# A change to a kernel

A Trainium2 kernel in raw Bass. Each change is traced through the code before it is run; then its result is given, and at the end why.

## The inputs

From the reference program:

~~~python
D_MODEL = 1024
BATCH = 1
SEQ = 256
DEPTH = 1
HEAD_DIM_A = 64
N_HEADS_A = 8
WIDTH_A = N_HEADS_A * HEAD_DIM_A
DILATED_BRANCHES = ((128, 1), (512, 4), (2048, 16))
N_HEADS_B = 8
QK_NOPE_DIM = 64
QK_ROPE_DIM = 32
V_HEAD_DIM = 64
QK_HEAD_DIM_B = QK_NOPE_DIM + QK_ROPE_DIM
Q_LORA_RANK = 768
KV_LORA_RANK = 256
WIDTH_B = N_HEADS_B * V_HEAD_DIM
ROPE_THETA = 10000.0
MIX_WIDTH = WIDTH_A + WIDTH_B
D_FF = 4 * D_MODEL
REL_BUCKETS = 32
REL_MAX_DIST = 2048
Q_BLOCK = 128
EPS = 1e-6
IN_SPLITS = (WIDTH_A, WIDTH_A, WIDTH_A, Q_LORA_RANK, KV_LORA_RANK, QK_ROPE_DIM)
IN_WIDTH = sum(IN_SPLITS)
DEPTH_2 = 2
PLE_DIM = 256
N_HEADS = 16
HEAD_DIM = 64
ATT_DIM = N_HEADS * HEAD_DIM
NSA_KV_HEADS = 4
NSA_KV_DIM = NSA_KV_HEADS * HEAD_DIM
CMP_BLOCK = 32
CMP_STRIDE = 16
CMP_HIDDEN = 256
SEL_BLOCK = 64
SEL_TOPN = 16
WINDOW = 512
NSA_Q_BLOCK = 64
NSA_PROJ = ATT_DIM + 6 * NSA_KV_DIM + 3 * N_HEADS
MOBA_KV_HEADS = 4
MOBA_KV_DIM = MOBA_KV_HEADS * HEAD_DIM
MOBA_BLOCK = 256
def setup_inputs(seed=0):
    out = dict(first_inputs(seed))
    for name, value in second_inputs(seed + 1).items():
        if name != "x":
            out[name + "_2"] = value
    return out
def setup_inputs(seed=0):
    import zlib
    import numpy as np
    out = dict(_drawn_inputs(seed))
    spreads = {}
    factors = {'qnorm_a_g': 4.199,
     'knorm_a_g': 4.011,
     'cq_norm_g': 5.852,
     'ckv_norm_g': 3.437,
     'qnorm_b_g': 3.586,
     'knorm_b_g': 3.232,
     'ln_ple_2': 5.016,
     'a_q_norm_2': 6.274,
     'a_k_norm_2': 4.851,
     'a_ck_pos_2': 7.173,
     'kv_norm_2': 3.31,
     'k_norm_shared_2': 5.31,
     'b_q_norm_2': 5.324,
     'moe_b_group_2': 6.15,
     'moe_b_expert_2': 3.996}
    for name, (base, spread) in spreads.items():
        noise = np.random.default_rng([zlib.crc32(name.encode()), seed]).standard_normal(out[name].shape)
        drawn = base * np.exp(spread * noise) if base else spread * noise
        out[name] = jnp.asarray(drawn.astype(out[name].dtype))
    for name, factor in factors.items():
        out[name] = (out[name] * factor).astype(out[name].dtype)
    return out
~~~

## The kernel

This version passes the check below. Parts that the changes do not touch are left out, as marked.

~~~python
import math
import numpy as np
TOKENS, TILES, P = 256, 2, 128
D_MODEL, KB = 1024, 8
HEADS_A, DIM_A = 8, 64
Q_RANK, KV_RANK, NOPE, ROPE = 768, 256, 64, 32
DIM_B = NOPE + ROPE
IN_WIDTH = 3 * HEADS_A * DIM_A + Q_RANK + KV_RANK + ROPE
NSA_WIDTH = 1024 + 6 * 256 + 48
HEADS, KV_HEADS, DIM = 16, 4, 64
N_CMP, CMP_PAD = 15, 16
EXPERTS, GROUPS, PER_GROUP = 32, 4, 8
SPAN = 384
MASKED = -1e30
EPS = 1e-6
SLOTS, SLOT, PAIRS = 8, 1024, 4
# ... lines 17 to 36 left out
    def put(name, value, rows=P):
        at, width = ROUTE[name]
# ... lines 39 to 63 left out
def constant_table():
    t = np.zeros((P, TABLE_WIDTH), np.float32)
    def put(name, value, rows=P):
        at, width = TABLE[name]
# ... lines 68 to 86 left out
    onehot = (t5_bucket(np.maximum(d, 0))[None] == np.arange(32)[:, None]) & real
# ... lines 88 to 95 left out
def build_program(nc, a, out):
# ... lines 97 to 105 left out
    def sem(name):
        return ctx.enter_context(nc.semaphore(name))
    bank = ctx.enter_context(nc.psum_tensor("bank", [P, 8, 512], F32))
# ... lines 109 to 115 left out
    rows = sb("rows", [P, TILES, D_MODEL])
    second_at = -(-nc.sbuf_base // 32) * 32
    second = sb("second", [P, 2048])
    x_high_at = -(-nc.sbuf_base // 32) * 32
    x_high = sb("x_high", [P, KB, TOKENS], F32R)
    arena_at = -(-nc.sbuf_base // 32) * 32
    arena = sb("arena", [P, 8320])
    work_at = -(-nc.sbuf_base // 32) * 32
# ... lines 124 to 129 left out
    raw = ring[:, 0:RAW * UNIT].rearrange("p (s n) -> p s n", s=RAW)
    weight_parts = nc.alloc_sbuf_tensor_at("weight_parts", [P, PAIRS, 2, SLOT], F32R,
                                           offset=region + SLOTS * SLOT * 4)
# ... lines 133 to 138 stand in the diff
    kv_low = nc.alloc_sbuf_tensor_at("kv_low", [P, KB, TOKENS], F32R, offset=mix_at)
    HIGH, LOW = 0, 1
    value_banks = bank[:, 6:8, :].rearrange("p t (h x d) -> p t h x d", h=4, x=2)
    def const(name, n=P):
        at, width = TABLE[name]
        return table[0:n, at:at + width]
    ident = const("ident")
    proj = arena[:, 0:2 * 2624].rearrange("p (t n) -> p t n", t=TILES)
    qb = arena[:, 5248:6784].rearrange("p (t n) -> p t n", t=TILES)
    kb = arena[:, 6784:8320].rearrange("p (t n) -> p t n", t=TILES)
    kvb = second[:, :].rearrange("p (t n) -> p t n", t=TILES)
# ... lines 150 to 169 left out
    gain_cq, gain_ckv = sb("gain_cq", [P, 6]), sb("gain_ckv", [P, 2])
    head_gain = sb("head_gain", [P, 8])
    gain_bq, gain_bk = sb("gain_bq", [P, DIM_B]), sb("gain_bk", [P, DIM_B])
    pos_rows = sb("pos_rows", [16, 2, P])
    cmp_pos = sb("cmp_pos", [P, 2, 16])
# ... lines 175 to 177 left out
    rel = sb("rel", [32, HEADS_A])
# ... lines 179 to 202 left out
    rope_k = sb("rope_k", [P, TILES, ROPE])
    bias_row = mix[0:HEADS_A, 0, 0:SPAN]
# ... lines 205 to 239 left out
        sem(n) for n in ("ident_loaded", "table_loaded", "small_loaded", "stored"))
# ... lines 241 to 249 left out
    squares_summed, roots_taken, rooted = (sem(n) for n in ("squares_summed", "roots_taken", "rooted"))
    turned, act_turned, dve_turned = sem("turned"), sem("act_turned"), sem("dve_turned")
    lin_made, act_took, dve_took = sem("lin_made"), sem("act_took"), sem("dve_took")
    squared, sums_ready, scale_ready = sem("squared"), sem("sums_ready"), sem("scale_ready")
    dve_step, pool_step, mix_step = sem("dve_step"), sem("pool_step"), sem("mix_step")
    bias_row_made, bias_row_ready = sem("bias_row_made"), sem("bias_row_ready")
    gains_scaled = sem("gains_scaled")
    pos_turned, pos_ready = sem("pos_turned"), sem("pos_ready")
    toep_spread, toep_ready = sem("toep_spread"), sem("toep_ready")
    angle_ready, sines_ready, latent_ready = sem("angle_ready"), sem("sines_ready"), sem("latent_ready")
    dve_scaled, pool_scaled = sem("dve_scaled"), sem("pool_scaled")
    scores_made, biased, probs_made, probs_turned, probT_ready, values_made, mixed = (
        sem(n) for n in ("scores_made", "biased", "probs_made", "probs_turned", "probT_ready", "values_made",
                         "mixed"))
    OPEN = 2
    c_scores, c_scored, c_shifted, c_exped, c_probs, c_turned, cT_ready, c_values, c_taken = (
        sem(n) for n in ("c_scores", "c_scored", "c_shifted", "c_exped", "c_probs", "c_turned", "cT_ready",
                         "c_values", "c_taken"))
# ... lines 268 to 270 left out
        sem(n) for n in ("doubled", "cmp_turned", "blocks_made", "cmp_hid_made", "gelu_done"))
    cmp_out_made, cmp_rows_ready, kc_turned, kcT_ready, gates_ready = (
        sem(n) for n in ("cmp_out_made", "cmp_rows_ready", "kc_turned", "kcT_ready", "gates_ready"))
# ... lines 274 to 277 left out
        sem(n) for n in ("chosen_made", "counted", "counts_ready", "slots_made", "place_made"))
    gathered, sorted_ready, shares_made, steps_ready, masks_ready = (
        sem(n) for n in ("gathered", "sorted_ready", "shares_made", "steps_ready", "masks_ready"))
# ... lines 281 to 288 left out
        sem(n) for n in ("ex_up", "ex_silu", "ex_hid", "ex_turned", "ex_kept", "ex_down", "ex_added"))
    acc_rounded, acc_split, combined = sem("acc_rounded"), sem("acc_split"), sem("combined")
    hid_made, bent, hid_scaled, hid_high, hid_ready, down_made, units_added = (
        sem(n) for n in ("hid_made", "bent", "hid_scaled", "hid_high", "hid_ready", "down_made", "units_added"))
# ... lines 293 to 298 left out
    splits = []
# ... lines 300 to 302 left out
        at = next_place[0]
# ... lines 304 to 314 left out
    def units():
# ... lines 316 to 319 left out
        waits[RAW - 1].append((lin_made, splits[-1]["made"]))
# ... lines 321 to 324 left out
    def expert_units():
# ... lines 326 to 329 left out
        for q in range(2, DEPTH):
            waits[q].append((lin_made, splits[-1]["made"]))
# ... lines 332 to 337 left out
    lins = []
    made = [0]
# ... lines 340 to 352 stand in the diff
                engine = "dve" if kind == "add" or (kind == "copy" and t == 1) else "act"
                took[engine] += 1
                group.append(dict(m=len(lins), width=width, t=t, operand=operand, dest=dest[:, t, c0:c0 + width],
                                  kind=kind, engine=engine, took=took[engine],
                                  scale=norm and norm["parts"][norm_part][3]["scale"][:, t:t + 1],
                                  rooted=norm and norm["rooted"] + norm_part + 1))
                lins.append(group[-1])
            numbers = []
            for kp in range(0, k, 2):
                number = len(splits)
                c = chunk(lambda x: x[:, 0:2 * width].rearrange("p (k n) -> p k n", k=2),
                          w.rearrange("(p k) n -> p k n", k=k)[:, kp:kp + 2, c0:c0 + width], 1,
                          (weights_split, number + 1))
                splits.append(dict(chunk=c, width=width, made=made[0] + TILES, stage=len(unit_at)))
                numbers.append(number)
                for t, job in enumerate(group):
                    job["made"] = made[0] + t + 1
                made[0] += TILES
            for job in group:
                job["splits"] = numbers
            jobs += group
            c0 += width
        return run(jobs)
    def run(jobs):
        for job in jobs:
            job["end"] = jobs[-1]["splits"][-1]
        return jobs
    turns = []
    turn_took = {"act": 0, "dve": 0}
    def turn(source, k, dests):
        jobs = []
        view = source.rearrange("p t (c k) -> p t k c", k=k)
        for j in range(0, k, 2):
            engines = ("act", "dve") if len(dests[0]) == 3 else (("act", "dve")[len(turns) % 2],)
            counts = {}
            for engine in engines:
                turn_took[engine] += 1
                counts[engine] = turn_took[engine]
            jobs.append(dict(m=len(turns), j=j, view=view, dests=dests, counts=counts))
            turns.append(jobs[-1])
        return jobs
    def turn_keys(view, dest, gain):
        counts = {}
        for engine in ("act", "dve"):
# ... lines 397 to 433 left out
    def norm(sources):
# ... lines 435 to 437 left out
        norms.append(n)
        return n
# ... lines 440 to 454 stand in the diff
    qa, ka, vb_q, vb_k = (heads(x, 8, d) for x, d in ((proj[:, :, 0:512], 64), (proj[:, :, 512:1024], 64), (qb, 96),
                                                      (kb, 96)))
    qaT, kaT, qbT, kbT = turned_heads(0, 4, P), turned_pairs(8), turned_heads(16, 8, 96), turned_heads(24, 8, 96)
    t_a = (turn_heads(heads(proj[:, :, 0:512], 4, P), 4, qaT, head_gain[:, 0:1]) +
           turn_pairs(heads(proj[:, :, 512:1024], 4, P), kaT, head_gain[:, 1:2]))
    t_b = turn_heads(vb_q, 8, qbT, None) + turn_heads(vb_k, 8, kbT, None)
    t_mix1 = turn(mix, KB, [(x_high, None, x_low)])
    l_o = linear(a["w_o"], KB, D_MODEL, x_parts, h, "add")
    n_ffn = norm([(h, rows, D_MODEL)])
    t_ffn = turn(h, KB, [(x_high, gains["norm_ffn_g"], x_low)])
# ... lines 465 to 515 left out
    def core(heads_here, at, gate=None, add=False):
        return dict(heads=heads_here, at=at, gate=gate, add=add)
    att_a = attention([core([dict(q=qaT[:, h_ // 2], k=kaT[:, h_ % 2, h_ // 2], v=(proj, 1024 + 64 * h_), bias="toep", head=h_)
# ... lines 519 to 556 left out
    def wait_small(eng):
        eng.wait_ge(small_loaded, 16 * len(small))
    def wait_table(eng):
        eng.wait_ge(table_loaded, 16)
    def act_norm(act, n):
        for i, (src, dest, width, r) in enumerate(n["parts"]):
            for t in range(TILES):
                nc.scalar.activation(dest[:, t, :], src[:, t, :], ACT.Square,
                                     accum_out=r["sum"][:, t:t + 1]).then_inc(squares_summed, 1)
            act.wait_ge(squares_summed, n["sums"] + TILES * (i + 1))
            act_root(act, r)
    def act_norm_squares(act, n):
        (src, dest, width, r), = n["parts"]
# ... lines 570 to 573 left out
    def act_root(act, r):
        nc.scalar.activation(r["root"], r["sum"], ACT.Sqrt, scale=1.0 / r["dim"],
                             bias=eps[0:r["sum"].shape[0], 0:1]).then_inc(roots_taken, 1)
# ... lines 577 to 581 left out
    def dve_root(dve, r, signal=None):
        dve.wait_ge(roots_taken, r["m"] + 1)
        dve_link(dve, nc.vector.reciprocal(r["first"], r["root"]))
        dve_link(dve, nc.vector.tensor_scalar(r["mean"], r["sum"], 1.0 / r["dim"], EPS, ALU.mult, ALU.add))
        dve_link(dve, nc.vector.tensor_tensor(r["tmp"], r["first"], r["first"], ALU.mult))
        dve_link(dve, nc.vector.tensor_tensor(r["mean"], r["tmp"], r["mean"], ALU.mult))
        dve_link(dve, nc.vector.tensor_scalar(r["tmp"], r["mean"], -0.5, 1.5, ALU.mult, ALU.add))
        last = nc.vector.tensor_tensor(r["scale"], r["first"], r["tmp"], ALU.mult)
        if signal is None:
            dve_link(dve, last)
        else:
            last.then_inc(signal, 1)
    def dve_norm(dve, n):
        for i, (src, dest, _, r) in enumerate(n["parts"]):
            dve_root(dve, r, rooted)
# ... lines 597 to 614 left out
    def pe_turn(pe, jobs):
        for j in jobs:
            wait_turn_bank(pe, j)
            b = 4 + j["m"] % 4
            for kk in range(2):
                for t in range(TILES):
                    mm = nc.tensor.transpose(bank[0:j.get("heads", P), b, kk * 256 + t * P:kk * 256 + (t + 1) * P],
                                             j["view"][:, t, j["j"] + kk, :], ident)
            mm.then_inc(turned, 1)
    def take_turn(eng, jobs, engine):
        for j in jobs:
# ... lines 626 to 666 left out
            for d in j["dests"]:
                dest, gain = d[0], d[1]
                if gain is None:
# ... lines 670 to 673 left out
                    elif split:
                        last = nc.vector.tensor_tensor(d[2][:, j["j"]:j["j"] + 2, :], src, to, ALU.subtract)
# ... lines 676 to 678 left out
                for kk in range(2):
# ... lines 680 to 683 left out
                    elif split:
                        last = nc.vector.scalar_tensor_tensor(out=d[2][:, k, :], in0=src, scalar=gain[:, k:k + 1],
# ... lines 686 to 690 left out
        for engine, s in (("act", act_turned), ("dve", dve_turned)):
# ... lines 692 to 694 left out
    def pe_linear(pe, jobs, turned_by=()):
        for group in zip(jobs[0::2], jobs[1::2]):
            for c, number in enumerate(group[0]["splits"]):
                if turned_by and group[0] is jobs[0]:
                    wait_turned(pe, turned_by[c:c + 1])
                pe.wait_ge(weights_split, number + 1)
                for j in group:
                    if c == 0 and j["m"] >= 4:
                        before = lins[j["m"] - 4]
                        pe.wait_ge(took_sem(before["engine"]), before["took"])
                    n = j["width"]
                    at = (j["t"] * P, (j["t"] + 1) * P)
                    for kk in range(2):
                        for i, (x, w) in enumerate(((HIGH, HIGH), (HIGH, LOW), (LOW, HIGH))):
                            mm = nc.tensor.matmul(bank[:, j["m"] % 4, 0:n], j["operand"][x][:, 2 * c + kk, at[0]:at[1]],
                                                  weight_parts[:, number % PAIRS, w, kk * n:(kk + 1) * n],
                                                  start=c == kk == i == 0,
                                                  stop=c == len(j["splits"]) - 1 and kk == 1 and i == 2)
                    mm.then_inc(lin_made, 1)
    def split(eng, number, engine):
# ... lines 715 to 718 left out
        if engine == "act":
            eng.wait_ge(*x["chunk"]["landed"])
            if number >= PAIRS:
                eng.wait_ge(lin_made, splits[number - PAIRS]["made"])
            if x["stage"] and (number < PAIRS or splits[number - PAIRS]["stage"] < x["stage"]):
                eng.wait_ge(*stage_done(x["stage"]))
            nc.scalar.copy(high, raw_weights).then_inc(weights_high, 1)
# ... lines 726 to 728 left out
    def split_first(eng, jobs, engine, lo=0, hi=PAIRS):
        first = jobs[0]["splits"][0]
        for number in range(first + lo, min(first + hi, jobs[0]["end"] + 1)):
            split(eng, number, engine)
    def take_linear(eng, jobs, engine):
        for group in zip(jobs[0::2], jobs[1::2]):
            for number in group[0]["splits"]:
                if number + PAIRS <= group[0]["end"]:
                    split(eng, number + PAIRS, engine)
            for j in group:
                if j["engine"] != engine:
                    continue
                eng.wait_ge(lin_made, j["made"])
                if j["rooted"]:
                    eng.wait_ge(rooted, j["rooted"])
                src = bank[:, j["m"] % 4, 0:j["width"]]
                if j["kind"] == "add":
                    nc.vector.tensor_tensor(j["dest"], j["dest"], src, ALU.add).then_inc(dve_took, 1)
                elif j["kind"] == "gate":
                    nc.scalar.activation(j["dest"], src, ACT.Sigmoid, scale=j["scale"]).then_inc(act_took, 1)
                elif j["rooted"] and engine == "act":
                    nc.scalar.activation(j["dest"], src, ACT.Copy, scale=j["scale"]).then_inc(act_took, 1)
                elif j["rooted"]:
                    nc.vector.tensor_scalar(j["dest"], src, j["scale"], None, ALU.mult).then_inc(dve_took, 1)
                elif engine == "act":
                    nc.scalar.copy(j["dest"], src).then_inc(act_took, 1)
                else:
                    nc.vector.tensor_copy(j["dest"], src).then_inc(dve_took, 1)
    def took_at(job):
        return took_sem(job["engine"]), job["took"]
    def wait_took(eng, jobs):
        for engine in ("act", "dve"):
            n = max((j["took"] for j in jobs if j["engine"] == engine), default=0)
            if n:
                eng.wait_ge(took_sem(engine), n)
    def scale_heads(engine, view, scale, signal):
        n, d = view.shape[2], view.shape[3]
        for t in range(TILES):
            last = engine.tensor_tensor(view[:, t], view[:, t], scale[:, t].unsqueeze(2).to_broadcast([P, n, d]),
                                        ALU.mult)
        last.then_inc(signal, 1)
    def pe_attention(pe, s, compressed=False):
# ... lines 771 to 794 left out
        for j in range(len(here) + 3):
# ... lines 796 to 801 left out
            if compressed and j == len(here):
                pe_turn_compressed(pe)
    flat_mix = mix[:, :, :].rearrange("p t n -> p (t n)")
    def dve_latent_sums(dve):
        dve.wait_ge(squared, 4)
        nc.vector.tensor_reduce(stat[:, 1390:1392], flat_mix[:, 1536:1600].rearrange("p (h d) -> p h d", d=32), AX.X,
                                ALU.add)
        dve_link(dve, nc.vector.tensor_reduce(r_bk["sum"], rows[:, 0, :].rearrange("p (h d) -> p h d", d=64), AX.X,
                                              ALU.add))
        by_tile = r_bk["sum"].rearrange("p (t h) -> p t h", t=TILES)
# ... lines 812 to 818 stand in the diff
                act.wait_ge(probs_turned, n - 3)
            for t, (lo, hi) in enumerate(((0, P), (P, SPAN))):
                at = t * 4 + n % 4
                last = nc.scalar.activation(prob[:, n % 4, lo:hi], logit[:, n % 4, lo:hi], ACT.Exp,
                                            bias=neg_max[:, n % 4, t:t + 1], scale=-1.0,
                                            accum_out=total[:, n // 4 % 2, at:at + 1])
            last.then_inc(probs_made, 1)
        def take_probs(n):
            act.wait_ge(probs_turned, n + 1)
            if n >= 2:
                act.wait_ge(values_made, n - 1)
            nc.scalar.copy(probT[:, n % 2, :], bank[:, 4 + n % 2, 0:SPAN]).then_inc(probT_ready, 1)
        first, count = s["first"], len(s["heads"])
        for j in range(count + 1):
            if j < count:
# ... lines 834 to 847 stand in the diff
                dve.wait_ge(probs_made, n - 3)
            src, to = bank[:, n % 4, 0:SPAN], logit[:, n % 4, :]
            if x["bias"] == "alibi":
                shift, scale = const("dist"), float(alibi_slopes()[x["head"]])
            elif x["bias"] == "toep":
                shift, scale = toep[:, x["head"], ::-1], -DIM_A ** -0.5
            else:
                shift, scale = const("causal"), -DIM_B ** -0.5
            for t, (lo, hi) in enumerate(((0, P), (P, SPAN))):
# ... lines 857 to 860 left out
        def link(ins):
            n_links[0] += 1
            ins.then_inc(mix_step, 1)
            dve.wait_ge(mix_step, n_links[0])
        def mix_core(number, c):
# ... lines 866 to 869 left out
                link(nc.vector.tensor_tensor(share4, share4, gates[:, :, c["at"]:c["at"] + 4, c["gate"]], ALU.mult))
            shares = share4.unsqueeze(3).to_broadcast([P, TILES, 4, 64])
# ... lines 872 to 879 left out
        for j in range(len(here) + 3):
            if j < len(here):
# ... lines 882 to 892 stand in the diff
                dve_weigh_compressed(dve)
    def pe_compressed_scores(pe):
# ... lines 895 to 912 left out
    def act_compressed(act):
        act.wait_ge(c_turned, 1)
        nc.scalar.copy(cT[:, :, :].rearrange("p x n -> p (x n)"), bank[:, 0, :]).then_inc(cT_ready, 1)
# ... lines 916 to 922 left out
    def dve_shift_compressed(dve):
        dve.wait_ge(c_scored, KV_HEADS)
        for t in range(TILES):
            last = nc.vector.tensor_tensor(cl[:, t], cl[:, t], const("neg_slope").unsqueeze(2).to_broadcast(
# ... lines 927 to 932 left out
    def dve_weigh_compressed(dve):
        rows_ = cl[:, :, :, :].rearrange("p t h n -> p (t h) n")
        dve.wait_ge(c_exped, 1)
        for t in range(TILES):
            valid = const("cmp_valid")[:, t * CMP_PAD:(t + 1) * CMP_PAD]
            last = nc.vector.tensor_tensor(cl[:, t], cl[:, t], valid.unsqueeze(1).to_broadcast([P, HEADS, CMP_PAD]),
# ... lines 939 to 963 left out
    def sp_units(sp):
        w_in = a["w_ff1"].rearrange("(p k) (u n) -> p u k n", k=KB, n=P)
        w_down = a["w_ff2"].rearrange("(u p) n -> p u n", p=P)
        def load_in(at, u):
            sp.dma_start(raw[:, at, 0:1024].rearrange("p (k n) -> p k n", k=KB), w_in[:, u]).then_inc(in_landed[at], 16)
# ... lines 969 to 973 left out
        for at in range(RAW):
# ... lines 975 to 997 left out
    def sp_experts(sp, layer):
# ... lines 999 to 1001 left out
        for b in range(BLOCKS):
# ... lines 1003 to 1018 left out
            sp.dma_start(expert_w[:, slot, 2048:3072].unsqueeze(1), low[:, ds(at, 1)]).then_inc(low_landed[slot], 16)
# ... lines 1020 to 1053 left out
    def act_high_in(act, u, i=0):
        act.wait_ge(in_landed[u % RAW], in_landed_at(u) + i * (BODY // RAW * 16))
        nc.scalar.copy(parts[:, u % 2, HIGH, 0:1024], raw[:, u % RAW, 0:1024]).then_inc(in_high, 1)
    def act_high_down(act, u, i=0):
        act.wait_ge(down_landed[u % RAW], down_landed_at(u) + i * (BODY // RAW * 16))
        act.wait_ge(down_made, OPEN + u - 1 + i * BODY)
        nc.scalar.copy(parts[:, u % 2, HIGH, 2048:3072], raw[:, u % RAW, 2048:3072]).then_inc(down_high, 1)
# ... lines 1061 to 1136 left out
        at, width = ROUTE[name]
# ... lines 1138 to 1158 left out
    def act_embed(act, layer, t):
        for half in range(2):
            act.wait_ge(embed_made, 4 * layer + 2 * t + half + 1)
            nc.scalar.copy(ple_y[t][:, half * 512:(half + 1) * 512], bank[:, EMBED_BANKS[t][half], :]).then_inc(
# ... lines 1163 to 1169 left out
        nc.tensor.matmul(bank[:, 2, 0:64], table_of("before"), chosen[:, :, :].rearrange("p t e -> p (t e)"), start=True,
                         stop=False, skip_group_check=True)
# ... lines 1172 to 1240 left out
    def act_experts(act, layer):
# ... lines 1242 to 1244 left out
        def copy_x(b):
# ... lines 1246 to 1248 left out
            nc.scalar.copy(block_high[:, b % 2], sorted_high[:, :, ds(at, P)]).then_inc(ex_copied, 1)
            if b >= 2:
                nc.scalar.copy(block_low[:, b % 2], sorted_low[:, :, ds(at, P)]).then_inc(ex_copied, 1)
# ... lines 1252 to 1255 left out
        nc.scalar.copy(shares[:, :, :].rearrange("p q e -> p (q e)"), bank[:, 6, 0:128]).then_inc(shares_kept, 1)
# ... lines 1257 to 1260 left out
        def round_acc(q):
            act.wait_ge(ex_added, first + EXPERTS + q)
            nc.scalar.copy(acc_high[:, q, :], acc[:, q * D_MODEL:(q + 1) * D_MODEL]).then_inc(acc_rounded, 1)
        def keep(b):
            act.wait_ge(ex_turned, first + b + 1)
            nc.scalar.copy(hidTs[:, b % 2, :], bank[:, 6 + b % 2, 0:P]).then_inc(ex_kept, 1)
# ... lines 1267 to 1280 left out
    def pe_experts(pe, layer):
# ... lines 1282 to 1300 left out
        def turn_hid(b):
# ... lines 1302 to 1306 left out
            nc.tensor.transpose(bank[:, 6 + b % 2, 0:P], hids[:, b % 2, :], ident).then_inc(ex_turned, 1)
# ... lines 1308 to 1394 left out
    def act_route(act, layer):
        act.wait_ge(shifted, layer + 1)
        nc.scalar.activation(rt[:, :, 168:173], rt[:, :, 160:165], ACT.Exp).then_inc(exped, 1)
        act.wait_ge(counted, layer + 1)
        nc.scalar.copy(counts[:, :], bank[0:EXPERTS, 1, 0:1].to_broadcast([EXPERTS, P])).then_inc(counts_ready, 1)
        act.wait_ge(slots_made, layer + 1)
        nc.scalar.copy(bounds[:, :, :].rearrange("p a e -> p (a e)"), bank[:, 1, 64:128]).then_inc(bounds_kept, 1)
# ... lines 1402 to 1404 left out
        def link(ins):
            ins.then_inc(step_link, 1)
            step_links[0] += 1
            pool.wait_ge(step_link, step_links[0])
# ... lines 1409 to 1451 left out
    def dve_route(dve, layer):
        v = nc.vector
        def link(ins):
            dve_link(dve, ins)
# ... lines 1456 to 1479 left out
        link(v.scalar_tensor_tensor(out=second_best, in0=picks[:, 0], scalar=2 * MASKED, in1=allowed, op0=ALU.mult,
                                    op1=ALU.add))
# ... lines 1482 to 1489 left out
        link(v.scalar_tensor_tensor(out=c1(38), in0=c1(172), scalar=1.0, in1=c1(37), op0=ALU.add, op1=ALU.mult))
# ... lines 1491 to 1505 left out
        for t in range(TILES):
            last = v.scalar_tensor_tensor(out=place[:, t, :], in0=table_of("place"), scalar=slot_of[:, 1, t:t + 1],
# ... lines 1508 to 1578 left out
        for wait in c["waits"]:
# ... lines 1580 to 1606 left out
    def _(pool):
        steps = [0]
        def link(ins):
            steps[0] += 1
            ins.then_inc(pool_step, 1)
            pool.wait_ge(pool_step, steps[0])
        g = nc.gpsimd
        cleared_keys = [0]
        def clear_keys(keys):
            for x in range(2):
                lo = 64 - 64 * x
                g.memset(keys[lo:lo + 64, x], 0.0).then_inc(keys_cleared, 1)
                cleared_keys[0] += 1
                pool.wait_ge(keys_cleared, cleared_keys[0])
# ... lines 1621 to 1625 left out
        for dest, src in small:
            pool.dma_start(dest, src, allow_slow_non_contiguous=True).then_inc(small_loaded, 16)
        pool.wait_ge(bias_row_ready, 1)
        pool.dma_start(toep_dram.rearrange("(h n) -> h n", h=HEADS_A), bias_row[:, :]).then_inc(toep_spread, 16)
        pool.wait_ge(toep_spread, 16)
# ... lines 1631 to 1638 stand in the diff
        pool.wait_ge(sines_ready, 2)
        wait_small(pool)
        q4, k4, kv4 = heads(qb, 8, 96), heads(kb, 8, 96), heads(kvb, 8, 128)
        sine, cosine = rope[:, 6], rope[:, 7]
        def turn_rope(t, x1, x2, n):
            cos = cosine[:, t].unsqueeze(1).to_broadcast([P, n, 16])
            sin = sine[:, t].unsqueeze(1).to_broadcast([P, n, 16])
# ... lines 1646 to 1652 left out
        for t in range(TILES):
            link(g.tensor_tensor(q4[:, t], q4[:, t], gain_bq[:, :].unsqueeze(1).to_broadcast([P, 8, DIM_B]), ALU.mult))
            turn_rope(t, q4[:, t, :, NOPE:NOPE + 16], q4[:, t, :, NOPE + 16:DIM_B], 8)
        for t in range(TILES):
            link(g.tensor_tensor(rope_k[:, t, :], proj[:, t, 2560:2592], gain_bk[:, NOPE:DIM_B], ALU.mult))
# ... lines 1658 to 1663 stand in the diff
                                   gain_bk[:, 0:NOPE].unsqueeze(1).to_broadcast([P, 8, NOPE]), ALU.mult)
        link(last)
        pool.wait_ge(scale_ready, 3)
        scale_heads(g, heads(qb, 8, 96), scales(r_bq, 0, 8), pool_scaled)
        scale_heads(g, heads(kb, 8, 96), scales(r_bk, 0, 8), pool_scaled)
# ... lines 1669 to 1671 left out
        for i in range(2):
            for t in range(TILES):
                src = proj[:, t, 1024 + 256 * i:1280 + 256 * i].rearrange("p (g d) -> p g d", d=64)
# ... lines 1675 to 1678 left out
        pool.wait_ge(lin_made, l_nsa[-1]["made"])
        for keys in (nksT, nkwT):
            clear_keys(keys)
        pool.wait_ge(scale_ready, 5)
# ... lines 1683 to 1686 left out
        pool.wait_ge(scale_ready, 6)
        scale_heads(g, mk, scales(r_mk, 0, 4), pool_scaled)
        pool.wait_ge(pool_scaled, 5)
        pool.wait_ge(lin_made, l_q[-1]["made"])
        clear_keys(mkT)
        pool_clear_acc(pool, 1)
        pool_steps(pool, 1)
    @block.tensor
    def _(pe):
        pe.sem_inc(down_made, OPEN)
# ... lines 1697 to 1722 stand in the diff
        pe.wait_ge(probT_ready, att_b["first"])
        pe.wait_ge(mixed, att_b["first"] // 4)
        pe_turn(pe, t_b)
# ... lines 1726 to 1728 left out
        pe_turn(pe, t_mix1)
        pe_linear(pe, l_o, t_mix1)
# ... lines 1731 to 1785 left out
        pe_attention(pe, att_n, compressed=True)
# ... lines 1787 to 1809 left out
    def _(act):
        def squares(dest, src, last=False):
            ins = nc.scalar.activation(dest, src, ACT.Square)
            if last:
                ins.then_inc(squared, 1)
        act.dma_start(table[:, 0:P], a["table"][:, 0:P]).then_inc(ident_loaded, 16)
        act.dma_start(gains["norm_mix_g"][:, :], a["norm_mix_g"].rearrange("(p k) -> p k", k=KB),
                      allow_slow_non_contiguous=True).then_inc(gain_loaded, 16)
        nc.scalar.preload_act_table(ACT.Copy)
# ... lines 1819 to 1860 stand in the diff
        take_turn(act, t_mix1[:2], "act")
        split_first(act, l_o, "act", 1, 2)
        take_turn(act, t_mix1[2:3], "act")
# ... lines 1864 to 1866 left out
        take_linear(act, l_o, "act")
        act.wait_ge(lin_made, l_o[-1]["made"])
# ... lines 1869 to 1883 left out
        act.wait_ge(sums_ready, 4)
# ... lines 1885 to 1894 left out
        act.wait_ge(sums_ready, 5)
# ... lines 1896 to 1900 left out
        for i in range(2):
            act.wait_ge(hid_turned, i + 1)
            nc.scalar.copy(cmp_hid[:, i].rearrange("p c n -> p (c n)"), bank[:, 2 * i + 1, 0:128]).then_inc(hid_kept, 1)
        act.wait_ge(sums_ready, 6)
        act_root(act, r_kc)
        act_attention(act, att_n, compressed=True)
# ... lines 1907 to 1930 left out
        act.wait_ge(sums_ready, 7)
        act_root(act, r_mk)
        for g in range(2):
# ... lines 1934 to 1938 left out
            act.wait_ge(sums_ready, 8 + g)
# ... lines 1940 to 1959 left out
    def _(dve):
        v = nc.vector
        def link(ins):
            dve_link(dve, ins)
        def steepen(r, lo, n):
            by_tile = r["scale"].rearrange("p (t h) -> p t h", t=TILES)
            link(v.tensor_tensor(by_tile, by_tile, const("neg_steep")[:, lo:lo + n].unsqueeze(1).to_broadcast(
                [P, TILES, n]), ALU.mult))
# ... lines 1968 to 1987 stand in the diff
        link(v.tensor_copy(posf[:, :], pos_i[:, :]))
        for t in range(TILES):
            last = v.tensor_scalar(rope[:, 0, t], const("inv_freq"), posf[:, t:t + 1], None, ALU.mult)
# ... lines 1991 to 1998 left out
        for src, part_of, dest in ((0, p1, 2), (2, p2, 3), (3, p3, 2)):
            link(v.scalar_tensor_tensor(out=rope[:, dest], in0=rope[:, 1], scalar=-part_of, in1=rope[:, src],
                                        op0=ALU.mult, op1=ALU.add))
        link(v.tensor_scalar(rope[:, 4], rope[:, 2], 3.1415925, -3.1415925, ALU.min, ALU.max))
# ... lines 2003 to 2028 stand in the diff
        take_turn(dve, t_mix1[:2], "dve")
        split_first(dve, l_o, "dve", 1, 2)
# ... lines 2031 to 2034 left out
        take_linear(dve, l_o, "dve")
# ... lines 2036 to 2052 left out
        v.tensor_reduce(r_nq["sum"], mix[:, :, :].rearrange("p t (h d) -> p (t h) d", d=64), AX.X,
                        ALU.add).then_inc(sums_ready, 1)
        take_linear(dve, l_nsa[6:8], "dve")
        dve_root(dve, r_nq, scale_ready)
        dve.wait_ge(scale_ready, 4)
# ... lines 2058 to 2061 left out
        for i in range(2):
            dve.wait_ge(cmp_turned, i + 1)
            for gr in range(4):
                for half in range(2):
# ... lines 2066 to 2068 left out
                    last = v.tensor_tensor(blocks[i][lo:lo + 64, :, gr, 0:N_CMP], src,
# ... lines 2070 to 2080 left out
        last.then_inc(sums_ready, 1)
# ... lines 2082 to 2087 left out
        v.tensor_reduce(r_kc["sum"], cmp_sq[:, :, :], AX.X, ALU.add).then_inc(sums_ready, 1)
# ... lines 2089 to 2104 left out
        dve_attention(dve, att_n, compressed=True)
# ... lines 2106 to 2129 left out
        v.tensor_reduce(r_mk["sum"], work[:, 0:512].rearrange("p (h d) -> p h d", d=64), AX.X,
                        ALU.add).then_inc(sums_ready, 1)
        take_linear(dve, l_q[0:2], "dve")
        dve_root(dve, r_mk, scale_ready)
        for g in range(2):
# ... lines 2135 to 2137 left out
            v.tensor_reduce(r_mq[g]["sum"], rows[:, g, :].rearrange("p (h d) -> p h d", d=64), AX.X,
                            ALU.add).then_inc(sums_ready, 1)
            dve_root(dve, r_mq[g], scale_ready)
            dve.wait_ge(scale_ready, 7 + g)
# ... lines 2142 to 2170 left out
def kernel(**inputs):
# ... lines 2172 to 2179 left out
    for name, value in given.items():
        arrays[f"in_{name}"] = value
        aps[name] = nc.dram_tensor(f"in_{name}", value.shape, mybir.dt.from_np(value.dtype),
                                   kind="ExternalInput").ap()
# ... lines 2184 to 2187 left out
~~~

## The check

Each version is built for the chip and then run in the instruction-level simulator with its race detector on. The run must end, and the outputs must be finite and agree with the reference within bounds. A version can fail by a data race, a semaphore race, a deadlock, NaN or inf, wrong values, a read of memory that it has not written, or a refusal by the build. The simulator fills memory that was never written with NaN and refuses most reads of bytes that still belong to an earlier tile.

## Change 1, to the kernel above

~~~diff
--- before.py
+++ after.py
@@ -133,6 +133,10 @@
     parts = nc.alloc_sbuf_tensor_at("parts", [P, 2, 2, UNIT], F32R, offset=region + RAW * UNIT * 4)
     turned_x = second[:, :].rearrange("p (k n) -> p k n", k=KB)
     x_low = nc.alloc_sbuf_tensor_at("x_low", [P, KB, TOKENS], F32R, offset=work_at + 4096)
+    cq_high = nc.alloc_sbuf_tensor_at("cq_high", [P, 6, TOKENS], F32R, offset=arena_at + 6784 * 4)
+    cq_low = nc.alloc_sbuf_tensor_at("cq_low", [P, 6, TOKENS], F32R, offset=second_at)
+    ckv_high = nc.alloc_sbuf_tensor_at("ckv_high", [P, 2, TOKENS], F32R, offset=work_at)
+    ckv_low = nc.alloc_sbuf_tensor_at("ckv_low", [P, 2, TOKENS], F32R, offset=work_at + 2048)
     hid_parts = nc.alloc_sbuf_tensor_at("hid_parts", [P, 2, 2, TOKENS], F32R, offset=work_at)
     embed_turned = junk[:, 0:512].rearrange("p (k n) -> p k n", k=2)
     kv_high = nc.alloc_sbuf_tensor_at("kv_high", [P, KB, TOKENS], F32R, offset=second_at)
@@ -340,13 +344,13 @@
     took = {"act": 0, "dve": 0}
     def took_sem(engine):
         return act_took if engine == "act" else dve_took
-    def linear(w, k, n_cols, operand, dest, kind, norm=None, norm_part=0):
+    def linear(w, k, n_cols, operand, dest, kind, norm=None, norm_part=0, at=0):
         jobs = []
         wide = [512] * (n_cols // 512)
         if n_cols % 512:
             rest = n_cols % 512 + (wide.pop() if n_cols % 512 < 256 else 0)
             wide += [rest] if rest <= 512 else [rest // 2, rest - rest // 2]
-        c0 = 0
+        c0 = at
         for width in wide:
             group = []
             for t in range(TILES):
@@ -440,15 +444,17 @@
     n_mix = norm([(h, rows, D_MODEL)])
     t_mix = turn(h, KB, [(x_high, gains["norm_mix_g"], x_low)])
     x_parts = (x_high, x_low)
-    l_in = linear(a["w_in"], KB, IN_WIDTH, x_parts, proj, "copy", n_mix)
+    l_lat = linear(a["w_in"], KB, Q_RANK + KV_RANK + ROPE, x_parts, proj, "copy", n_mix, at=1536)
+    l_qa = linear(a["w_in"], KB, 512, x_parts, proj, "copy", n_mix, at=0)
+    l_ka = linear(a["w_in"], KB, 512, x_parts, proj, "copy", n_mix, at=512)
     n_lat = norm([(proj[:, :, 1536:2304], rows[:, :, 0:Q_RANK], Q_RANK),
                   (proj[:, :, 2304:2560], rows[:, :, Q_RANK:Q_RANK + KV_RANK], KV_RANK)])
-    t_cq = turn(proj[:, :, 1536:2304], 6, [(x_high[:, 0:6, :], gain_cq, x_low[:, 0:6, :])])
-    t_ckv = turn(proj[:, :, 2304:2560], 2, [(x_high[:, 6:8, :], gain_ckv, x_low[:, 6:8, :])])
-    l_uq = linear(a["w_uq"], 6, Q_RANK, x_parts, qb, "copy", n_lat, 0)
-    l_ukv = linear(a["w_ukv"], 2, 1024, (x_high[:, 6:8, :], x_low[:, 6:8, :]), kvb, "copy",
-                   n_lat, 1)
-    run(l_in + l_uq + l_ukv)
+    t_cq = turn(proj[:, :, 1536:2304], 6, [(cq_high, gain_cq, cq_low)])
+    t_ckv = turn(proj[:, :, 2304:2560], 2, [(ckv_high, gain_ckv, ckv_low)])
+    l_uq = linear(a["w_uq"], 6, Q_RANK, (cq_high, cq_low), qb, "copy", n_lat, 0)
+    l_ukv = linear(a["w_ukv"], 2, 1024, (ckv_high, ckv_low), kvb, "copy", n_lat, 1)
+    l_va = linear(a["w_in"], KB, 512, x_parts, proj, "copy", n_mix, at=1024)
+    run(l_lat + l_qa + l_ka + l_uq + l_ukv + l_va)
     r_a = root(32, DIM_A)
     r_bq = root(16, DIM_B)
     r_bk = root(16, DIM_B)
@@ -812,7 +818,7 @@
         nc.vector.tensor_tensor(by_tile, by_tile, stat[:, 1390:1392].unsqueeze(2).to_broadcast([P, TILES, 8]),
                                 ALU.add).then_inc(sums_ready, 1)
         dve.wait_ge(sums_ready, 3)
-    def act_attention(act, s, compressed=False, latent=False):
+    def act_attention(act, s, compressed=False):
         def exps(n):
             act.wait_ge(biased, n + 1)
             if n >= 4:
@@ -834,14 +840,10 @@
                 exps(first + j)
             if j:
                 take_probs(first + j - 1)
-            if latent and j == 2:
-                act.wait_ge(sums_ready, 3)
-                act_root(act, r_bq)
-                act_root(act, r_bk)
             if compressed and j == 3:
                 act.wait_ge(c_shifted, 1)
                 nc.scalar.activation(cl[:, :, :, :], cl[:, :, :, :], ACT.Exp).then_inc(c_exped, 1)
-    def dve_attention(dve, s, compressed=False, latent=False):
+    def dve_attention(dve, s, compressed=False):
         def bias(n, x):
             dve.wait_ge(scores_made, n + 1)
             if n >= 4:
@@ -882,11 +884,6 @@
                 bias(first + j, here[j])
             if j >= 6 and j % 4 == 2:
                 mix_core(first // 4 + (j - 6) // 4, s["cores"][(j - 6) // 4])
-            if latent and j == 1:
-                dve_latent_sums(dve)
-            if latent and j == 3:
-                dve_root(dve, r_bq, scale_ready)
-                dve_root(dve, r_bk, scale_ready)
             if compressed and j == 1:
                 dve_shift_compressed(dve)
             if compressed and j == 4:
@@ -1631,8 +1628,6 @@
         for at, n in ((0, 256), (256, P)):
             pool.dma_start(toep[:, :, at:at + n], bass.AP(toep_dram.tensor, 1, [[1, P], [SPAN, HEADS_A], [1, n]])
                            ).then_inc(toep_ready, 16)
-        pool.wait_ge(lin_made, l_uq[-1]["made"])
-        clear_keys(kaT)
         wait_took(pool, l_uq)
         pool.wait_ge(squared, 2)
         pool.wait_ge(sums_ready, 1)
@@ -1658,6 +1653,9 @@
             turn_rope(t, rope_k[:, t, 0:16].unsqueeze(1), rope_k[:, t, 16:32].unsqueeze(1), 1)
         for t in range(TILES):
             g.tensor_copy(k4[:, t, :, NOPE:DIM_B], rope_k[:, t].unsqueeze(1).to_broadcast([P, 8, ROPE]))
+        pair_of_keys = max(n for n in l_va[0]["splits"] if n % PAIRS == 1)
+        pool.wait_ge(lin_made, splits[pair_of_keys]["made"])
+        clear_keys(kaT)
         wait_took(pool, l_ukv)
         for t in range(TILES):
             last = g.tensor_tensor(k4[:, t, :, 0:NOPE], kv4[:, t, :, 0:NOPE],
@@ -1697,26 +1695,29 @@
         pe.wait_ge(cleared, 1)
         pe.wait_ge(ident_loaded, 16)
         pe_turn_tiles(pe, t_mix, [(x_loaded[t], 16) for t in range(TILES)])
-        pe_linear(pe, l_in[:4], t_mix)
+        pe_linear(pe, l_lat, t_mix)
+        pe_linear(pe, l_qa)
         wait_small(pe)
         wait_table(pe)
-        nc.tensor.matmul(bank[0:HEADS_A, 4, 0:SPAN], rel[:, :], const("onehot", 32), start=True,
+        nc.tensor.matmul(bank[0:HEADS_A, 7, 0:SPAN], rel[:, :], const("onehot", 32), start=True,
                          stop=True).then_inc(bias_row_made, 1)
         for i in range(2):
-            mm = nc.tensor.transpose(bank[:, 5, i * 16:(i + 1) * 16], pos_rows[:, i, :], ident[0:16, 0:16])
+            mm = nc.tensor.transpose(bank[:, 7, SPAN + i * 16:SPAN + (i + 1) * 16], pos_rows[:, i, :],
+                                     ident[0:16, 0:16])
         mm.then_inc(pos_turned, 1)
-        pe_linear(pe, l_in[4:])
+        wait_took(pe, l_lat)
+        pe_turn(pe, t_cq)
+        pe_linear(pe, l_ka)
         pe.wait_ge(bias_row_ready, 1)
         pe.wait_ge(pos_ready, 1)
-        wait_took(pe, l_in)
-        pe_turn(pe, t_cq)
         pe_turn(pe, t_ckv)
         pe_linear(pe, l_uq, t_cq)
         pe_linear(pe, l_ukv, t_ckv)
+        pe_linear(pe, l_va)
         pe.wait_ge(dve_scaled, 2)
         pe_turn(pe, t_a)
         wait_turned(pe, t_a)
-        wait_took(pe, l_ukv)
+        wait_took(pe, l_va)
         pe.wait_ge(keys_cleared, 2)
         pe_attention(pe, att_a)
         pe.wait_ge(pool_scaled, 2)
@@ -1819,42 +1820,50 @@
         act.wait_ge(cleared, 1)
         act.wait_ge(gain_loaded, 16)
         take_turn(act, t_mix[:1], "act")
-        split_first(act, l_in, "act", 0, 1)
+        split_first(act, l_lat, "act", 0, 1)
         take_turn(act, t_mix[1:2], "act")
-        split_first(act, l_in, "act", 1, 2)
+        split_first(act, l_lat, "act", 1, 2)
         take_turn(act, t_mix[2:], "act")
-        split_first(act, l_in, "act", 2)
+        split_first(act, l_lat, "act", 2)
         act.dma_start(table[:, P:TABLE_WIDTH], a["table"][:, P:TABLE_WIDTH]).then_inc(table_loaded, 16)
         for t in range(TILES):
             act.wait_ge(x_loaded[t], 16)
         act_norm(act, n_mix)
-        take_linear(act, l_in[:8], "act")
+        take_linear(act, l_lat, "act")
+        wait_took(act, l_lat)
+        act_norm(act, n_lat)
+        take_linear(act, l_qa, "act")
+        wait_small(act)
+        take_turn(act, t_cq, "act")
+        take_linear(act, l_ka, "act")
+        take_turn(act, t_ckv, "act")
+        wait_took(act, l_qa + l_ka)
+        for t in range(TILES):
+            squares(rows[:, t], proj[:, t, 0:1024], last=t == 1)
         act.wait_ge(angle_ready, 1)
         nc.scalar.activation(rope[:, 6], rope[:, 4], ACT.Sin).then_inc(sines_ready, 1)
         nc.scalar.activation(rope[:, 7], rope[:, 5], ACT.Sin).then_inc(sines_ready, 1)
-        wait_small(act)
-        act.wait_ge(gains_scaled, 2)
-        take_linear(act, l_in[8:], "act")
-        wait_took(act, l_in)
-        take_turn(act, t_cq, "act")
-        take_turn(act, t_ckv, "act")
-        act_norm(act, n_lat)
-        for t in range(TILES):
-            squares(rows[:, t], proj[:, t, 0:1024], last=t == 1)
+        take_linear(act, l_uq[:2], "act")
         act.wait_ge(sums_ready, 1)
         act_root(act, r_a)
-        take_linear(act, l_uq, "act")
+        take_linear(act, l_uq[2:], "act")
         wait_took(act, l_uq)
         act.wait_ge(toep_spread, 16)
         squares(flat_mix[:, 0:1536], arena[:, 5248:6784], last=True)
         take_linear(act, l_ukv, "act")
-        take_turn(act, t_a, "act")
         wait_took(act, l_ukv)
         for t in range(TILES):
             squares(rows[:, 0, t * 512:(t + 1) * 512].rearrange("p (h d) -> p h d", d=64),
                     heads(kvb, 8, 128)[:, t, :, 0:NOPE], last=t == 1)
         squares(flat_mix[:, 1536:1600].rearrange("p (t d) -> p t d", t=TILES), proj[:, :, 2560:2592], last=True)
-        act_attention(act, att_a, latent=True)
+        act.wait_ge(sums_ready, 3)
+        act_root(act, r_bq)
+        act_root(act, r_bk)
+        take_linear(act, l_va, "act")
+        act.wait_ge(gains_scaled, 2)
+        take_turn(act, t_a, "act")
+        nc.scalar.preload_act_table(ACT.Exp)
+        act_attention(act, att_a)
         take_turn(act, t_b, "act")
         act_attention(act, att_b)
         split_first(act, l_o, "act", 0, 1)
@@ -1968,20 +1977,23 @@
         dve.sem_inc(down_split, OPEN)
         dve.wait_ge(gain_loaded, 16)
         take_turn(dve, t_mix[:1], "dve")
-        split_first(dve, l_in, "dve", 0, 1)
+        split_first(dve, l_lat, "dve", 0, 1)
         take_turn(dve, t_mix[1:2], "dve")
-        split_first(dve, l_in, "dve", 1, 2)
+        split_first(dve, l_lat, "dve", 1, 2)
         take_turn(dve, t_mix[2:], "dve")
-        split_first(dve, l_in, "dve", 2)
+        split_first(dve, l_lat, "dve", 2)
         dve_norm(dve, n_mix)
-        take_linear(dve, l_in[:4], "dve")
+        take_linear(dve, l_lat, "dve")
+        take_linear(dve, l_qa, "dve")
+        dve_norm(dve, n_lat)
         wait_small(dve)
         wait_table(dve)
         dve.wait_ge(bias_row_made, 1)
-        v.scalar_tensor_tensor(out=bias_row[:, :], in0=bank[0:HEADS_A, 4, 0:SPAN], scalar=DIM_A ** 0.5,
+        v.scalar_tensor_tensor(out=bias_row[:, :], in0=bank[0:HEADS_A, 7, 0:SPAN], scalar=DIM_A ** 0.5,
                                in1=const("log_count", HEADS_A), op0=ALU.mult, op1=ALU.add).then_inc(bias_row_ready, 1)
         dve.wait_ge(pos_turned, 1)
-        v.tensor_copy(cmp_pos[:, :, :].rearrange("p i j -> p (i j)"), bank[:, 5, 0:32]).then_inc(pos_ready, 1)
+        v.tensor_copy(cmp_pos[:, :, :].rearrange("p i j -> p (i j)"), bank[:, 7, SPAN:SPAN + 32]).then_inc(pos_ready, 1)
+        take_turn(dve, t_cq, "dve")
         for col in (2, 6):
             v.tensor_scalar(head_gain[:, col:col + 1], head_gain[:, col:col + 1], DIM ** -0.5, None,
                             ALU.mult).then_inc(gains_scaled, 1)
@@ -2003,26 +2015,28 @@
         link(v.scalar_tensor_tensor(out=rope[:, 3], in0=rope[:, 4], scalar=-1.0, in1=rope[:, 4], op0=ALU.mult,
                                     op1=ALU.max))
         v.tensor_scalar(rope[:, 5], rope[:, 3], -1.0, math.pi / 2, ALU.mult, ALU.add).then_inc(angle_ready, 1)
-        take_linear(dve, l_in[4:], "dve")
-        wait_took(dve, l_in)
-        take_turn(dve, t_cq, "dve")
+        take_linear(dve, l_ka, "dve")
         take_turn(dve, t_ckv, "dve")
-        dve_norm(dve, n_lat)
         dve.wait_ge(squared, 1)
         v.tensor_reduce(r_a["sum"], rows[:, :, :].rearrange("p t (h d) -> p (t h) d", d=64), AX.X,
                         ALU.add).then_inc(sums_ready, 1)
+        take_linear(dve, l_uq[:2], "dve")
         dve_root(dve, r_a, scale_ready)
         dve.wait_ge(scale_ready, 1)
         scale_heads(v, qa, scales(r_a, 0, 8), dve_scaled)
+        take_linear(dve, l_uq[2:], "dve")
         scale_heads(v, ka, scales(r_a, 8, 8), dve_scaled)
-        take_linear(dve, l_uq, "dve")
         dve.wait_ge(squared, 2)
         v.tensor_reduce(r_bq["sum"], flat_mix[:, 0:1536].rearrange("p (h d) -> p h d", d=96), AX.X,
                         ALU.add).then_inc(sums_ready, 1)
         take_linear(dve, l_ukv, "dve")
+        dve_latent_sums(dve)
+        dve_root(dve, r_bq, scale_ready)
+        dve_root(dve, r_bk, scale_ready)
+        take_linear(dve, l_va, "dve")
         take_turn(dve, t_a, "dve")
         dve.wait_ge(toep_ready, 32)
-        dve_attention(dve, att_a, latent=True)
+        dve_attention(dve, att_a)
         take_turn(dve, t_b, "dve")
         dve_attention(dve, att_b)
         split_first(dve, l_o, "dve", 0, 1)
~~~

### Trace

1. The diff, in order.
   - New aliases: `cq_high` on arena words 6784 to 8319 (the bytes of `kb`), `cq_low` on the first 1536 words of `second` (`kvb`), `ckv_high` and `ckv_low` on the first 4096 bytes of work, below `x_low`.
   - `linear` gains `at`.
   - `l_in` becomes `l_lat`, `l_qa`, `l_ka` and `l_va`, with `l_va` last. `t_cq` and `t_ckv` get new destinations.
   - `latent` hooks leave both attention functions.
   - Pool: `clear_keys(kaT)` moves and gets a new wait.
   - PE: new order; the bias row and pos transposes both go to bank 7.
   - ACT and DVE: new order, plus an Exp table preload.

2. Numbering. `l_lat` has 1056 columns, so widths are 512, 272, 272: three groups of four splits, 0..11, jobs m=0..5. `l_qa` has splits 12..15 (m=6,7), `l_ka` 16..19 (m=8,9). `l_uq` (widths 512, 256) has 20..25 (m=10..13), `l_ukv` 26,27 (m=14..17), `l_va` 28..31 (m=18,19). Columns from 1536 end at 2592, inside the 2624 row. Creation order equals the order on PE, ACT and DVE, so `made`, `took` and `splits` stay monotonic.

3. Are all splits produced? `split_first` gives 0..3. `l_lat` gives 4..15, `l_qa` 16..19, `l_ka` 20..23. `l_uq[:2]` gives 24..26, `l_uq[2:]` 27..29, and `l_ukv` 30,31. In `l_va`, 28+4=32 exceeds `end`=31, so nothing more. `run(l_lat + ... + l_va)` sets that `end`. Each split exists before PE's matching group needs it.

4. PE start. `l_lat` m=4 waits for m=0 taken, and `l_qa` m=6,7 for m=2,3; ACT and DVE take those first. Splits 12..15 are made before the third `l_lat` group is taken, so `l_qa` runs. `l_ka` needs 16..19, which come from `take_linear(l_qa)`. ACT reaches that after `wait_took(act, l_lat)` and `act_norm(n_lat)`, neither of which needs PE beyond `l_lat`. DVE's `dve_norm(n_lat)` follows ACT's roots. No cycle here.

5. Bank 7. Turn banks are `4 + m % 4`: `t_mix` uses 4..7, `t_cq` 4,5,6 and `t_ckv` 7. `pe_linear(l_lat, t_mix)` waits for every `t_mix` turn to be consumed, so bank 7 is free for the bias row. PE waits `bias_row_ready` and `pos_ready` before `t_ckv`, so it does not overwrite unread data. Columns 0..383 and 384..415 fit in 512.

6. Does DVE's read of the bias row meet the pos transposes? DVE waits `bias_row_made` and reads bank 7, partitions 0..7. PE writes bank 7 columns 384..415 after the bias matmul with no wait on DVE. The bytes are disjoint, but bank and quadrant are the same and no semaphore orders them; the old code had banks 4 and 5. The Trainium skill's PSUM page says TensorE writing and VectorE reading one bank and quadrant at once raises `PSUM_COLLISION`. Overlap in time needs DVE at the semaphore before the transposes end. DVE must first copy m=7 after `l_qa` and then run the reciprocal chain of `dve_norm(n_lat)` twice, while PE goes from `l_qa` to one 384-column matmul and two 16-column transposes. It is late unless `wait_small` or `wait_table` holds PE, and DVE passes the same waits. `value_banks` also splits banks 6 and 7 into an `x` of 2 per head, which looks like two cores sharing a bank at disjoint columns; the lines that use it are left out. This stays the main open risk: real as a missing order, unlikely as an overlap.

7. `cq_high` over `kb`. ACT writes it in `take_turn(t_cq)`; `l_uq` reads it. The pool's `g.tensor_copy(k4...)` overwrites it after `wait_took(pool, l_uq)`, which follows the last `l_uq` matmul. `qb` ends at word 6784, so the copies of `l_uq` do not touch it. Closed.

8. `cq_low` over `kvb`. Copies of `l_ukv` wait for their own `lin_made`. The skill's TensorE page says matmuls complete in program order, so `l_uq` has finished reading. Closed.

9. `ckv_high` and `ckv_low` take 2048 bytes each and end exactly where `x_low` starts. Other views of those first work bytes are left out. The attention buffers are written only after `l_va` on PE. The pool's `turn_rope` temporaries are also left out; the retained `sums_ready, 1` wait would suit `rows`. Nothing printed conflicts.

10. `x_high` and `x_low` must survive to `l_va`. The next printed writer of `x_high` is `t_mix1`, behind attention. Logits are written after `scores_made`, later on PE than `l_va`. Closed.

11. Key slots. `n % PAIRS == 1` in 28..31 gives 29, the last user of pair 1. Pool waits for `splits[29]["made"]` before `clear_keys(kaT)`. With the turned keys in pair 1, as the wait implies, nothing still reads them. Turned data arrives after `l_va`, since `pe_turn(pe, t_a)` follows it. PE waits `keys_cleared, 2` before scores. Pool has no unmet wait on the way: `squared, 2`, `sums_ready, 1` and `sines_ready` come from ACT and DVE steps that need from the pool only what it does earlier, such as `toep_spread`.

12. ACT against DVE, middle part. DVE: `t_cq`, rope angles, `l_ka`, `t_ckv`, wait `squared, 1`. ACT: `t_cq`, `l_ka`, `t_ckv`, `wait_took(l_qa + l_ka)`, squares, `angle_ready`, sines, `l_uq[:2]`, `sums_ready, 1`, root. DVE took `l_ka` before its wait, and sends `angle_ready` before `l_ka`. The `r_a` sum is signalled before DVE's own `l_uq[:2]`, and ACT's splits 24..26 come before its wait. No cycle.

13. In-place scaling of `qa` is after `squared, 1`, so ACT has read `proj[:, t, 0:1024]`. ACT rewrites `rows` for `kvb` only after `sums_ready, 1`. Squares into `mix` wait `toep_spread, 16`, so the bias row has been sent.

14. Removed hooks. `dve_latent_sums` waits `squared, 4`; ACT gives it after `wait_took(l_ukv)`, which DVE satisfies first. ACT's `sums_ready, 3` then lets `r_bq` and `r_bk` be rooted in creation order, so `roots_taken` still matches. `scale_ready` reaches 3 for the pool.

15. Tail. PE's `wait_took(pe, l_va)` covers all four linear banks, because the counts are monotonic, and covers V in `proj`. ACT's `gains_scaled, 2` wait precedes `t_a`, its first printed use of `head_gain`. `wait_small` precedes `gain_cq` on both engines. `preload_act_table(ACT.Exp)` has the form of the Copy preload.

16. Weighing: the schedule has no cycle, every reused buffer is behind a count, and the counts agree. The riskiest new access is DVE's bank 7 read against the pos transposes, unordered but byte-disjoint and far apart in time; bank 7's reuse by `t_ckv` is closed by `pe.wait_ge(bias_row_ready, 1)` and `pos_ready`. For buffers, `wait_took(pool, l_uq)` closes the `kb` alias. The forecast is a pass, with the bank conflict as the leading alternative.

Verdict before the run: it passes the check (chance of passing: 72 in 100).

### Result

The version failed with a data race.

~~~text
PsumBankConflict: PSUM bank conflict (core 0): DVE READ(bank) and the earlier PE WRITE(bank) both use PSUM bank 7, partitions 0-31, and nothing orders them: the earlier instruction is PE instruction #211 and engine DVE is only synchronized with PE instructions through #209.
Prior Instruction I-1370 :  PE Matmult out=[dt.float32@bank_set+3984:[[4096, 128], [1, 16]]] in=[dt.float32@table_set:[[1916, 16], [1, 16]], dt.float32@pos_rows_set+128:[[256, 16], [1, 128]]] start_tensor_calc=True stop_tensor_calc=True is_transpose=True tile_size=(32, 128) tile_position=(0, 0)  update:S[pos_turned]++1
Current Instruction I-10155 : DVE TensorScalarPtr wait:S[bias_row_made]>=1 out=[dt.float32@mix_set:[[2048, 8], [1, 384]]] in=[dt.float32@bank_set+3584:[[4096, 8], [1, 384]], 8, dt.float32@table_set+1480:[[1916, 8], [1, 384]]] op0=AluOpType.mult reverse0=False op1=AluOpType.add reverse1=False apply_transpose=False is_tensor_scalar_addr=False is_scalar_tensor_tensor=True is_tensor_tensor_scan=False negate_second_output=False  update:S[bias_row_ready]++1
~~~

## Trying a fix

Step 6 found this fault. PE instruction #211 is the second pos transpose into bank 7, while `bias_row_made` orders DVE only through #209, the bias matmul. DVE's bias row read must also wait for `pos_turned`, which PE raises without needing DVE in between.

~~~diff
--- before.py
+++ after.py
@@ -1990,7 +1990,7 @@
         wait_table(dve)
         dve.wait_ge(bias_row_made, 1)
+        dve.wait_ge(pos_turned, 1)
         v.scalar_tensor_tensor(out=bias_row[:, :], in0=bank[0:HEADS_A, 7, 0:SPAN], scalar=DIM_A ** 0.5,
                                in1=const("log_count", HEADS_A), op0=ALU.mult, op1=ALU.add).then_inc(bias_row_ready, 1)
-        dve.wait_ge(pos_turned, 1)
         v.tensor_copy(cmp_pos[:, :, :].rearrange("p i j -> p (i j)"), bank[:, 7, SPAN:SPAN + 32]).then_inc(pos_ready, 1)
         take_turn(dve, t_cq, "dve")
~~~

Both DVE reads of bank 7 now follow both transposes, and PE's existing waits on `bias_row_ready` and `pos_ready` still guard `t_ckv`. Counts are unchanged, and no cycle arises because PE needs nothing from DVE between the bias matmul and the transposes. The transposes leave the bias row's columns intact. The remaining risk is a hidden second fault, such as a left-out pool temporary overlapping `ckv_high` or `ckv_low`; a pass is more likely. Chance of passing: 77 in 100.

The patched version failed with a data race.

~~~text
RaceCondition: Serialization hazard (Pool instruction with Q7 core 4 writing SBUF partitions 64-79 then Pool instruction with Q7 core 0 writing SBUF partitions 64-79): the earlier instruction is Pool instruction #88 and engine Pool is only synchronized with Pool instructions through #86 when the current instruction issues; two Q7 cores both reading, or both writing, the same 16 SBUF partitions at the same time can corrupt data and hang the Pool engine (seen on trn2 hardware). Make the Pool engine wait for the earlier instruction's completion before it issues the current one.
Earlier instruction:
I-929 :  PL TensorCopy out=[dt.float32@arena_set+7616:[[8320, 128], [96, 8], [1, 32]]] in=[dt.float32@rope_k_set+32:[[64, 128], [0, 8], [1, 32]]] 
Current instruction:
[cut]
~~~

### A second try, on top of the first

The first cause and patch held: the bank 7 report is gone, and a fault it hid shows. Pool instruction #88 writes at arena word 7616 = 6784 + 768 + 64, so it is the t=1 `g.tensor_copy(k4...)`. From partition 0, core 4 serves partitions 64-79. The current instruction is cut, but its core 0 on partitions 64-79 fits the first memset of `clear_keys(kaT)`, `keys[64:128, 0]`. Pool is synchronized only through #86, before both copies. The change moved `clear_keys(kaT)` directly behind these bare copies; `lin_made` counts PE work and does not cover them. Pool must wait for the copies' completion before the memset. Wrapping each in `link` supplies this, leaving the key clearing where its pair is free. The printed `clear_keys(mkT)` already follows a `pool_scaled` wait.

~~~diff
--- before.py
+++ after.py
@@ -1653,5 +1653,5 @@
             turn_rope(t, rope_k[:, t, 0:16].unsqueeze(1), rope_k[:, t, 16:32].unsqueeze(1), 1)
         for t in range(TILES):
-            g.tensor_copy(k4[:, t, :, NOPE:DIM_B], rope_k[:, t].unsqueeze(1).to_broadcast([P, 8, ROPE]))
+            link(g.tensor_copy(k4[:, t, :, NOPE:DIM_B], rope_k[:, t].unsqueeze(1).to_broadcast([P, 8, ROPE])))
         pair_of_keys = max(n for n in l_va[0]["splits"] if n % PAIRS == 1)
         pool.wait_ge(lin_made, splits[pair_of_keys]["made"])
~~~

Each copy now raises `pool_step` and Pool waits for it, so both finish before the memset at partition 64. `clear_keys` waits after each memset, which covers the return to partition 0. `steps` keeps the later `link(last)` count right, and the copies depend on nothing issued later. A left-out fixed count on `pool_step`, or another hidden fault such as an overlap in the first work bytes, remains possible but less likely than a pass. Chance of passing: 80 in 100.

The patched version passed the check.

The run confirms both orders together; the `link` hunk was not run alone, and nothing was run on a chip. The second message's current instruction is cut, so the memset is named from its core, its partitions and its place behind the copies. That the keys of `kaT` lie in pair 1 rests on left-out lines. The patch cures both faults and keeps the change whole. It gives up DVE's bias row read beside the pos transposes. The `link` on the t=0 copy is more order than needed, since each core finishes its share of that copy before the t=1 copy. No printed place still needs mending.

## Why change 1 failed

The deciding rule is order per bank and quadrant, which the Trainium skill's PSUM page gives: disjoint columns of one bank do not excuse a missing wait. Before the change, banks 4 and 5 held the two products apart, so a wait on `bias_row_made` alone was enough.

The second fault has its own rule. Successive Pool instructions are not a barrier between Q7 cores, and the cores are counted from the start partition of the operand. When the start moves from partition 0 to 64, another core takes over the same 16 partitions, so where both instructions write them, or both read them, Pool must first wait for the earlier instruction's completion. Before the change, `clear_keys(kaT)` stood ahead of the bare `g.tensor_copy(k4...)` lines, and what followed them was a `g.tensor_tensor` that also starts at partition 0.

On a chip the missing order is real: an overlap raises `PSUM_COLLISION` and mostly corrupts the read. No run shows whether the accesses overlap in time. If the loads behind `wait_small` or `wait_table` hold PE until DVE has ended `dve_norm(dve, n_lat)`, DVE can be waiting on `bias_row_made` when the bias matmul ends.

The trace in hindsight. Step 6 reached the first fault exactly, then discounted it as "late", and step 16 set it aside as "byte-disjoint and far apart in time". The waits that DVE shares with PE do not keep it late: a late load can hold both engines and bring them together. The discount also assumed a check of timing, while the stated check looks for unordered accesses, and the cited page guards by bank × quadrant. The printed order of `dve.wait_ge(bias_row_made, 1)`, the read, then `dve.wait_ge(pos_turned, 1)` decided it. The appeal to `value_banks` as a precedent was unsupported, since its users are not shown.

Step 11 closed `clear_keys(kaT)` on PE readers alone. It did not ask which Pool instruction now stands in front of the memset at partition 64, or whether Pool waits for it. The run after the first try showed that the failing version held this second fault too, hidden behind the first. The patched version makes Pool wait there. Step 2's split and job counts recount correctly.

To carry over. When PSUM results are packed into one bank that had separate banks, a read must be ordered against every PE write to that bank and quadrant, not only the write of its own columns: either the reader waits for the write, or PE waits for the reader before it writes. A missing order is a fault in itself; a guess about timing does not close it. When a Pool instruction moves, compare its start partition with those of its new neighbours: where the change puts different Q7 cores on the same 16 partitions, both reading or both writing, Pool needs a wait for the earlier instruction's completion or an explicit drain between them.
